# A change to a kernel

A Trainium2 kernel in Tile. Each change is traced through the code before it is run; then its result is given, and at the end why.

## The inputs

From the reference program:

~~~python
D_MODEL = 1024
BATCH = 1
SEQ = 1024
DEPTH = 1
PLE_DIM = 256
D_RG = D_MODEL // 2
RG_BLOCKS = 8
RG_BLOCK = D_RG // RG_BLOCKS
CONV_WIDTH = 4
RG_C = 8.0
D_HG = D_MODEL // 2
HG_HEAD_DIM = 128
HG_HEADS = D_HG // HG_HEAD_DIM
HG_CHUNK = 64
D_MIX = D_RG + D_HG
D_IN = 2 * D_RG + 4 * D_HG
EPS = 1e-6
DEPTH_2 = 2
CHUNK = 64
Q_BLOCK = 128
N_A = DEPTH_2 // 2
N_B = DEPTH_2 - N_A
ALPHA = (2.0 * DEPTH_2) ** 0.25
BETA = (8.0 * DEPTH_2) ** -0.25
A_HEAD_DIM = 64
A_HEADS = D_MODEL // A_HEAD_DIM
LORA_W = 64
LORA_A = 64
LORA_G = 128
GN_EPS = 64e-5
B_HEAD_DIM = 64
B_HEADS = D_MODEL // (2 * B_HEAD_DIM)
SUBLN_EPS = 1e-5
REL_BUCKETS = 32
REL_MAX_DIST = 128
D_FF = 4 * D_MODEL
LN_EPS = 1e-5
_drawn_inputs = setup_inputs
def setup_inputs(seed=0):
    out = dict(first_inputs(seed))
    for name, value in second_inputs(seed + 1).items():
        if name != "x":
            out[name + "_2"] = value
    return out
def setup_inputs(seed=0):
    import zlib
    import numpy as np
    out = dict(_drawn_inputs(seed))
    spreads = {}
    factors = {'rg_ba': 8.0,
     'rg_bx': 7.06,
     'hg_lb': 8.0,
     'ple_norm_w': 3.186,
     'b_ple_gate': 3.121,
     'a_w1_2': 8.0,
     'a_w2_2': 8.0,
     'a_a0_2': 7.095,
     'a_k_k_2': 6.255,
     'a_k_a_2': 5.414,
     'a_lnx_g_2': 5.913,
     'a_lnx_b_2': 8.0,
     'b_subln_g_2': 5.21}
    for name, (base, spread) in spreads.items():
        noise = np.random.default_rng([zlib.crc32(name.encode()), seed]).standard_normal(out[name].shape)
        drawn = base * np.exp(spread * noise) if base else spread * noise
        out[name] = __import__('jax').numpy.asarray(drawn.astype(out[name].dtype))
    for name, factor in factors.items():
        out[name] = (out[name] * factor).astype(out[name].dtype)
    return out
~~~

## The kernel

This version passes the check below. Parts that the changes do not touch are left out, as marked.

~~~python
import math
from contextlib import ExitStack
import concourse.bass as bass
from concourse import mybir
F32 = mybir.dt.float32
F32R = mybir.dt.float32r
I32 = mybir.dt.int32
AF = mybir.ActivationFunctionType
ALU = mybir.AluOpType
AX = mybir.AxisListType
PSUM = bass.MemoryType.PSUM
DRAM = bass.MemoryType.DRAM
# ... lines 13 to 37 left out
        self.a, self.na, self.b, self.n, self.at = a, na, b, na + nb, {}
# ... lines 39 to 42 left out
        self.at[tag] = i + 1
        return (self.a if i % self.n < self.na else self.b).tile(shape, dtype, tag=tag, **kw)
class Net:
# ... lines 46 to 50 left out
    def pool(self, ctx, name, bufs, side="left", space=None):
# ... lines 52 to 83 left out
        hi = wp.tile([P, nk, n], F32R, tag="wh", name="wh")
        lo = wp.tile([P, nk, n], F32R, tag="wl", name="wl")
# ... lines 86 to 90 left out
                raw = wp.tile([P, kk, width], F32, tag="wr", name="wr", bufs=self.wraw)
# ... lines 92 to 96 left out
    def mm3(self, ps, wl, xr, ks, first=True, last=True):
        nc = self.nc
        n = len(ks)
        for i, k in enumerate(ks):
            ah, al = wl(k)
            bh, bl = xr(k)
# ... lines 103 to 111 left out
            ps = pp.tile([P, 512], F32, tag="ax", name="psT", bufs=self.axb)
# ... lines 113 to 149 left out
    def stage1(self, yh, yl):
        nc, t = self.nc, self.t
        with ExitStack() as ctx:
# ... lines 153 to 158 left out
            with ExitStack() as c2:
                xp = self.pool(c2, "x1", 2)
                nw = self.rowvec(xp, t["norm_mix_w"][0], "nmw")
                for h in range(2):
                    ssq = xp.tile([P, 4], F32, name="ssq")
                    xs = []
                    for i in range(4):
# ... lines 166 to 170 left out
                        xs.append(x)
# ... lines 172 to 174 left out
                    for i in range(4):
                        m = 4 * h + i
                        self.stt(xs[i], xs[i], rs[:, i : i + 1], nw, ALU.mult, ALU.mult)
                        def put(g, ps, m=m):
                            self.split(uh[:, 4 * g : 4 * g + 4, cols(m)], ul[:, 4 * g : 4 * g + 4, cols(m)], ps)
                        self.tok_to_feat(pp, xs[i], put)
# ... lines 181 to 293 left out
            pr = pp.tile([P, 512], F32, tag="ax", name="pr")
            nc.tensor.matmul(out=pr, lhsT=self.gw["rg_wa"][:, j], rhs=y, start=True, stop=True)
            pi = pp.tile([P, 512], F32, tag="ax", name="pi")
# ... lines 297 to 368 left out
            pv = pp.tile([P, 512], F32, tag="ax", name="pv")
# ... lines 370 to 390 left out
            pk = pp.tile([P, 512], F32, tag="ax", name="pk")
# ... lines 392 to 395 left out
            psc = pp.tile([P, 512], F32, tag="ax", name="psc")
# ... lines 397 to 403 left out
            pds = [pp.tile([P, 512], F32, tag="ax", name="pd") for b in range(2)]
# ... lines 405 to 417 left out
            po = pp.tile([P, 512], F32, tag="ax", name="po")
# ... lines 419 to 437 left out
            py = pp.tile([P, 512], F32, tag="ax", name="py")
# ... lines 439 to 457 left out
            pt = ep.tile([P, 2, T], F32, name="pt")
# ... lines 459 to 461 left out
                ps = pp.tile([P, 512], F32, tag="ax", name="psp")
# ... lines 463 to 536 left out
    def stage3a(self, cx, xf, abd, vd, wkv):
        nc, t = self.nc, self.t
        with ExitStack() as ctx:
# ... lines 540 to 544 left out
            kp = self.pool(ctx, "ks", NK)
# ... lines 546 to 562 left out
                raw = wp.tile([P, D], F32, tag="wr", name="lraw", bufs=2)[:48]
# ... lines 564 to 567 left out
                    raw = wp.tile([P, D], F32, tag="wr", name="lraw", bufs=2)
# ... lines 569 to 581 left out
                    m = mp.tile([P, 2, H2], F32R, tag="lm", name="lm")
# ... lines 583 to 588 left out
                raw = wp.tile([P, NK, n], F32, tag="wr", name="lraw", bufs=2)
                nc.sync.dma_start(out=raw, in_=t[nm][0].rearrange("(k p) f -> p k f", p=P))
                wh = wp.tile([P, NK, P], F32R, tag="lwh", name="lwh", bufs=1)
# ... lines 592 to 601 left out
            def steps_mix(i, h, dst):
                return [lambda k=k: dst.append(mix1(i, k, h, "m")) for k in range(NK)]
            def unit_v(nh, q):
                return self.unit(wp, t["a_w_v_2"][0], 2 * q * P, 2, [512 * nh], 512)
            def steps_v(h, xv, first=None):
                t0 = h * H2
                st = {"w": first}
                def step(nh, q):
                    if q == 0:
                        st["ps"] = [pp.tile([P, 512], F32, tag="ax", name="psv") for _ in range(4)]
                    ps = st["ps"]
                    wh, wl = st.pop("w", None) or unit_v(nh, q)
                    for m in range(4):
                        self.mm3(
                            ps[m],
                            lambda k: (xv[2 * q + k][0][:, cols(m)], xv[2 * q + k][1][:, cols(m)]),
                            lambda k: (wh[:, k], wl[:, k]), range(2), q == 0, q == 3,
                        )
                        if q == 3:
                            v = wk.tile([P, 512], F32, tag="wk", name="v")
                            v3 = v.rearrange("p (b j n) -> p b j n", b=2, n=64)
                            nc.scalar.copy(out=v3, in_=ps[m].rearrange("p (j b n) -> p b j n", b=2, n=64))
                            nc.sync.dma_start(
                                out=vd[t0 + m * P : t0 + m * P + P, :, 256 * nh : 256 * nh + 256],
                                in_=v.rearrange("p (b x) -> p b x", b=2),
                            )
                return [lambda nh=nh, q=q: step(nh, q) for nh in range(2) for q in range(4)]
# ... lines 629 to 633 left out
            def steps_k(xk, ks, n16):
                st = {}
                def step(f):
                    if f == 0:
                        st["pn"] = pp.tile([P, 512], F32, tag="lo", name="pn", bufs=1)[:48]
                    pn = st["pn"]
                    p = dense("a_w_k_2", f, xk)
                    kr = kp.tile([P, 512], F32, tag="kr", name="kr")
                    nc.scalar.copy(out=kr, in_=p)
                    sq = wk.tile([P, 512], F32, tag="wk", name="sq")
                    self.act(sq, p, AF.Square, scale=self.vec["a_k_k_2"][:, f : f + 1])
                    w = self.heads[:, 14 - 2 * f : 62 - 2 * f]
                    nc.tensor.matmul(out=pn, lhsT=w, rhs=sq, start=f == 0, stop=f == NK - 1)
                    ks.append(kr)
                    if f == NK - 1:
                        s, y, a = (wk.tile([P, 512], F32, tag="wk", name=n)[:48] for n in ("s16", "y16", "a16"))
                        self.ts(s, pn, 1e-24, ALU.max)
                        self.newton(y, a, s)
                        yr = lp.tile([48, 512], F32R, tag="n16", name="n16")
                        nc.scalar.copy(out=yr, in_=y)
                        self.tt(yr[32:48], y[32:48], yr[32:48].bitcast(F32), ALU.subtract)
                        n16.append(yr)
                return [lambda f=f: step(f) for f in range(NK)]
            def steps_wa(h, out):
                st = {}
                def step(i, k):
                    if k == 0:
                        st["ps"] = pp.tile([P, 512], F32, tag="lo", name="psl", bufs=1)
                        st["w"] = lora_w(("a_w1_2", "a_a1_2")[i], 64)
                    ps = st["ps"]
                    lora1(ps, st["w"], (1, 4)[i], h, k, k == 0, k == NK - 1)
                    if k == NK - 1:
                        x = wk.tile([P, H2], F32, tag="wk", name="sx")
                        self.act(x, ps, (AF.Tanh, AF.Copy)[i])
                        xh = lp.tile([P, H2], F32R, tag=f"th{i}", name="th")
                        if i == 0:
                            out.append(lp.tile([P, H2], F32R, tag="tl", name="tl"))
                        out.append(xh)
                        r = slice(64 * i, 64 * i + 64)
                        nc.scalar.copy(out=xh, in_=x)
                        self.tt(out[0][r], x[r], xh[r].bitcast(F32), ALU.subtract)
                return [lambda i=i, k=k: step(i, k) for i in range(2) for k in range(NK)]
            def steps_g(h):
                st = {}
                def step(k):
                    if k == 0:
                        st["ps"] = pp.tile([P, 512], F32, tag="lo", name="psl", bufs=1)
                        st["w"] = lora_w("a_g1_2", 128)
                    lora1(st["ps"], st["w"], 5, h, k, k == 0, k == NK - 1)
                    if k == NK - 1:
                        g = wk.tile([P, H2], F32, tag="wk", name="g")
                        self.sigmoid(g, st["ps"])
                        self.split(self.sgh[:, half(h)], self.sgl[:, half(h)], g)
                return [lambda k=k: step(k) for k in range(NK)]
            def steps_r(h, xr, ks, n16, la):
                tail = []
                def step(f):
                    if f < NK:
                        ps = self.time_mix_pe(pp, f, n16[0], la, cst)
                        pr = dense("a_w_r_2", f, xr)
                    if len(tail) > 1 or f >= NK:
                        self.time_mix_bonus(pp, *tail.pop(0))
                    if f < NK:
                        tail.append(self.time_mix(wk, mp, f, h, pr, ks[f], ps, cst, abd))
                return [lambda f=f: step(f) for f in range(NK + 2)]
            def weave(main, *sides):
                for i, s in enumerate(main):
                    for sd in sides:
                        for z in sd[len(sd) * i // len(main) : len(sd) * (i + 1) // len(main)]:
                            z()
                    s()
            def solves(q):
                kw = {"tag": "mm", "bufs": 3} if q else {"tag": "ax"}
                s = w.solve(q, lambda name: pp.tile([P, 512], F32, name=name, **kw))
                return s["scores"] + s["start"] + s["subs"] + s["finish"]
            xs = {"k": [], "v": []}
            first = unit_v(0, 0)
            weave(steps_mix(3, 0, xs["v"]))
            consts()
            ks, n16, la, xr = [], [], [], []
            weave(steps_v(0, xs["v"], first), steps_mix(2, 0, xs["k"]), steps_wa(0, la))
            weave(steps_k(xs["k"], ks, n16), steps_mix(0, 0, xr), steps_g(0))
            cx.close()
            w = wkv()
            xs = {"k": [], "v": []}
            mixes = steps_mix(2, 1, xs["k"])
            weave(steps_r(0, xr, ks, n16, la), mixes[:3])
# ... lines 721 to 728 stand in the diff
        self.ts(y.bitcast(I32), x.bitcast(I32), -0.5, ALU.mult, MAGIC, ALU.add)
        for _ in range(3):
            self.tt(a, x, y, ALU.mult)
            self.stt(a, a, -0.5, y, ALU.mult, ALU.mult)
            self.stt(y, a, 1.5, y, ALU.add, ALU.mult)
    def time_mix_pe(self, pp, f, n16, la, cst):
        nc = self.nc
        tl = la[0]
        ps = []
        for b in range(2):
            r = slice(64 * b, 64 * b + 64)
            w = cst["w2"][b]
            p = pp.tile([P, 512], F32, tag="ax", name="psl2")
            nc.tensor.matmul(out=p, lhsT=w[:, cols(f)], rhs=la[1 + b], start=True, stop=False)
            nc.tensor.matmul(out=p, lhsT=w[r, cols(f)], rhs=tl[r], start=False, stop=True)
            ps.append(p)
        pn = pp.tile([P, 512], F32, tag="ax", name="pnb")
        nc.tensor.matmul(out=pn, lhsT=cst["b48"][:, f], rhs=n16, start=True, stop=True)
        return ps[0], ps[1], pn
    def time_mix(self, wk, mp, f, h, pr, kr, ps, cst, abd):
        nc = self.nc
        pw, pa, pn = ps
        hv = cst["hv"]
        def tmp(name):
            return wk.tile([P, 512], F32, tag="wk", name=name)
        def v3(x):
            return x.rearrange("p (c n) -> p c n", n=64)
        fc = slice(f, f + 1)
        sg = tmp("sg")
        self.sigmoid(sg, pw, hv[:, 0, fc])
        ta = tmp("ta")
        self.act(ta, pa, AF.Tanh, scale=0.5, bias=hv[:, 1, fc])
        kk = tmp("kk")
        self.stt(kk, kr, self.vec["a_k_k_2"][:, fc], pn, ALU.mult, ALU.mult)
        cs = tmp("cs")
        art = wk.tile([P, 8, 2, 64], F32, tag="ab", name="art", bufs=2)
        bkt = mp.tile([P, 2, H2], F32R, tag="lm", name="bkt").bitcast(F32)
        bkt = bkt.rearrange("p a b -> p (a b)").rearrange("p (c a x) -> p c a x", a=2, x=64)
        nc.vector.tensor_tensor_scan(out=cs, data0=self.scan, data1=sg, initial=0.0, op0=ALU.mult, op1=ALU.add)
        pt = wk.tile([P, 8, 65], F32, tag="pt", name="pt", bufs=2)
        nc.gpsimd.memset(pt[:, :, 0:1], 1.0)
        self.act(pt[:, :, 1:65], v3(cs), AF.Exp, scale=-WDEC)
        ip = sg
        self.act(ip, cs, AF.Exp, scale=WDEC)
        nc.scalar.copy(out=self.pc[:, f, 8 * h : 8 * h + 8], in_=pt[:, :, 64])
        aa, rr, bb, kt = art[:, :, 0], art[:, :, 1], bkt[:, :, 0], bkt[:, :, 1]
        self.tt(aa, v3(kk), pt[:, :, 0:64], ALU.mult)
        self.stt(kk, ta, 1.0, kk, ALU.add, ALU.mult)
        self.act(ta, ta, AF.Identity, scale=hv[:, 2, fc], bias=hv[:, 3, fc])
        self.stt(bb, v3(kk), -0.5, v3(ip), ALU.mult, ALU.mult)
        self.tt(ta, kr, ta, ALU.mult)
        self.tt(kt, v3(ta), v3(ip), ALU.mult)
        self.tt(rr, v3(pr), pt[:, :, 1:65], ALU.mult)
        pd = ip
        self.tt(v3(pd), rr, kt, ALU.mult)
        for n, x in enumerate((art, bkt)):
            nc.sync.dma_start(out=abd[n, f * P : f * P + P, 8 * h : 8 * h + 8], in_=x)
        return f, h, pd, cst
    def time_mix_bonus(self, pp, f, h, pd, cst):
        nc = self.nc
        pb = pp.tile([P, 512], F32, tag="ax", name="pb")
        for m in range(4):
            nc.tensor.matmul(out=pb[:, 2 * m : 2 * m + 2], lhsT=pd[:, cols(m)], rhs=cst["rk"][:, f], start=True, stop=True)
        nc.scalar.copy(
            out=self.bonus[:, 4 * h : 4 * h + 4, 2 * f : 2 * f + 2], in_=pb[:, 0:8].rearrange("p (m n) -> p m n", n=2)
        )
    def stage3b(self, abd, vd, yod, wkv):
        nc, t = self.nc, self.t
        NC, GQ = T // 64, wkv.GQ
        with ExitStack() as ctx:
            mp = [self.pool(ctx, "merge0", 1), None]
            gps = [None] + [self.pool(ctx, f"grp{i}", 1) for i in (1, 2)]
            wkv.op = self.pool(ctx, "off", 2)
            gps[0] = self.pool(ctx, "grp0", 1)
            gp = self.pool(ctx, "grp", 2)
            mp[1] = self.pool(ctx, "merge1", 1)
            qp = self.pool(ctx, "seq", 2)
            gn = self.pool(ctx, "gn", 1)
            ep = self.pool(ctx, "epi", 2)
            lp = self.pool(ctx, "lnx", 1)
# ... lines 809 to 882 left out
        lo, hi = slice(0, 64), slice(64, 128)
# ... lines 884 to 1058 left out
    def tail(self, fx, wa, srcd, pre, pd, w, resd, ln1, w1, w2, ln2, outd, feats):
# ... lines 1060 to 1064 left out
        with ExitStack() as ctx:
# ... lines 1066 to 1072 left out
            wp = Ring(wa, 3, self.pool(ctx, "wmb", 2), 2)
# ... lines 1074 to 1176 left out
        lm = sp.tile([P, 256], F32, name="lm")
# ... lines 1178 to 1208 left out
    def attention(self, ctx, cx, fx, wa, pd, stripd, kqd, fxd, w, resd):
        nc, t = self.nc, self.t
        xh, xl = fx
        with ExitStack() as c2:
# ... lines 1213 to 1222 left out
            def project(u, h, pool, tag):
                src, d, sc = ((t["b_w_kv_2"], 0, 1.0), (t["b_w_q_2"][0], 2, 0.125))[u // 8]
                r = slice(u % 8 * P, u % 8 * P + P)
                if h == 0:
                    ws[u] = self.unit(wa, src, 0, NK, [r.start], P)
# ... lines 1228 to 1240 left out
            def value(p, m):
                if m == 0:
                    vst["u"] = [self.unit(wa, t["b_w_kv_2"], H2 * n, 4, [D + 256 * p], 256) for n in range(2)]
# ... lines 1244 to 1303 left out
            def part(q, m):
                if m == 0:
                    wst["u"] = self.unit(wa, w, 0, 4, [256 * q], 256)
# ... lines 1307 to 1317 left out
        lo, hi = slice(0, 64), slice(64, 128)
# ... lines 1319 to 1389 left out
                pt = ek.tile([P, NT, P], F32, tag="pt", name="pt")
# ... lines 1391 to 1451 left out
    def run(self, out):
# ... lines 1453 to 1488 left out
        wa = self.pool(ctx, "wma", 3)
        c4 = ExitStack()
        fx = self.feat_pool(c4)
        self.tail(
            fx, wa, yod, None, None, t["a_w_o_2"][0], x1d, (lng[0, 0], lnb[0, 0]),
# ... lines 1494 to 1496 left out
        fx, X = self.attention(ctx, c4, fx, wa, pd, stripd, kqd, fxd, t["b_w_o_2"][0], x3d)
        self.tail(
            fx, wa, None, X, pd, t["b_w_o_2"][0], x3d, (lng[1, 0], lnb[1, 0]),
# ... lines 1500 to 1507 left out
        self.lo = (slice(0, 32), slice(64, 96))
# ... lines 1509 to 1513 left out
        keys, lo, hi = self.keys, self.lo, self.hi
# ... lines 1515 to 1551 left out
            X = sp.tile([P, 32, 32], F32, tag="sx", name="sx")[:nb]
# ... lines 1553 to 1577 left out
        nc, lo, hi, GQ = self.nc, self.lo, self.hi, self.GQ
# ... lines 1579 to 1588 left out
        nc, lo, hi = self.nc, self.lo, self.hi
# ... lines 1590 to 1619 left out
    same = (i[:, None] // 64) == (i[None, :] // 64)
# ... lines 1621 to 1660 left out
~~~

## The check

Each version is built for the chip and then run in the instruction-level simulator with its race detector on. The run must end, and the outputs must be finite and agree with the reference within bounds. A version can fail by a data race, a semaphore race, a deadlock, NaN or inf, wrong values, a read of memory that it has not written, or a refusal by the build. The simulator fills memory that was never written with NaN and refuses most reads of bytes that still belong to an earlier tile. Tile gives a tile its slot at its first write; tiles of one tag take their slots in the order in which the code first writes them, while other ready work may be reordered; a deadlock over slots is found when the kernel is built.

## Change 1, to the kernel above

~~~diff
--- before.py
+++ after.py
@@ -721,8 +721,9 @@
             for z in mixes[3:]:
                 z()
             ks, n16, la, xr = [], [], [], []
+            wa, no = steps_wa(1, la), lambda: None
             weave(steps_k(xs["k"], ks, n16), steps_mix(3, 1, xs["v"]), steps_g(1), solves(0))
-            weave(steps_v(1, xs["v"]), steps_mix(0, 1, xr), steps_wa(1, la), [lambda: None] * 40 + solves(1))
+            weave(steps_v(1, xs["v"]), steps_mix(0, 1, xr), wa, solves(1))
             weave(steps_r(1, xr, ks, n16, la))
         return w
     def newton(self, y, a, x):
~~~

### Trace

1. The diff has two edits. The first adds `wa, no = steps_wa(1, la), lambda: None` before the `steps_k` weave; it touches only Python names. The second puts `wa` in the `steps_v(1, ...)` weave, where `steps_wa(1, la)` stood, and drops the pad `[lambda: None] * 40` from in front of `solves(1)`. Tags in reach include `ax` (psv), `lo` (psl), `mm` with bufs 3 (solve), `wk`, `th0`, `th1`, `tl`.

2. Does the added line parse as intended? The right side is a tuple of two: the list, and a lambda whose body is `None`. So `wa` is the list of steps and `no` a function. No printed line reads `no`. The names `w` and `ks` are not rebound. Whether left-out lines of `stage3a` use a `wa` of their own cannot be seen; the printed signature `stage3a(self, cx, xf, abd, vd, wkv)` has none.

3. Does the early call emit anything? `steps_wa` makes `st = {}`, defines `step`, and returns `[lambda i=i, k=k: step(i, k) ...]`. The `pp.tile` and `lora_w` calls are inside `step`, reached at k == 0. So nothing is allocated or written early, and the slots of `lo`, `tl` and `th0` are taken only when the weave calls the lambdas.

4. Which `la` does it capture? `ks, n16, la, xr = [], [], [], []` comes directly above the new line, and nothing rebinds `la` between there and `weave(steps_r(1, xr, ks, n16, la))`. It is one list object. After the 16 steps it holds tl, th0, th1, in the order that `la[0]` and `la[1 + b]` need. `out[0][r]` at i = 0 finds tl, since it is appended before xh.

5. Trips of the weave: main is `steps_v`, 8 steps. `steps_wa` has 2*8 = 16, so the slice is 2i : 2i+2, from 0:2 at i = 0 through 8:10 at i = 4 to 14:16 at i = 7. `steps_mix(0, 1, xr)` has 8, one each. With L solve steps the slice is L*i//8 : L*(i+1)//8, which starts at 0 and ends at L. No step is lost or repeated, and order within the list stays. Before, the first 40 of 40+L entries were empty, so the solve began later. Now it begins at i = 0.

6. Is the data of the second solve ready earlier? It reads what `time_mix` stored through `abd[n, ..., 8 * h : 8 * h + 8]`. The only writes before this weave are those of `steps_r(0, ...)`, h = 0, all of which are issued before `solves(0)`. `steps_r(1)` comes after the weave in both versions. So the set of writes before the solve is the same with or without the pad, and removing it moves the solve past no producer. The semaphores for these DMAs come from the tracked reads and writes.

7. Is the second solve now mixed with the first? `solves(0)` is a side of the `steps_k` weave, and its last slice ends at its full length before the next `weave` call. `solves(1)` is evaluated as an argument of the second weave, so even Python work in `w.solve(1, ...)` follows all of the first solve. The order between the two solves stands.

8. Can PSUM slots form a cycle? `steps_v` holds four `ax` tiles from q = 0 to q = 3, twice. Had the solve used `ax`, starting it between them could matter, but `kw = {"tag": "mm", "bufs": 3} if q else {"tag": "ax"}` gives q = 1 the `mm` tag. In this weave `steps_wa` asks for `lo`, `steps_v` for `ax`, and the mix steps show no PSUM tile. So only the solve draws on `mm`. Its own order of `mm` tiles is unchanged, since nothing comes between them under that tag.

9. SBUF slots: `steps_v` takes `v` from `wk` and frees it by its DMA; sx and psl rotate through `wk` and `lo` in the same relative order as before. The solve takes `sx` from its pool `sp`. No printed solve tile is drawn from `wk` or `lp`. The solve body is mostly left out, so a shared tag there cannot be excluded by the print.

10. Space and banks: no tag, bufs, shape or pool changes, so both totals stand. The accumulation groups of psv, psl and the solve are in different live tiles, hence different banks; interleaving their matmuls clears no other group's has_written bits, which the Trainium skill's PSUM page ties to the bank and quadrant written.

11. Weighing: the first edit only builds closures early; the second only starts an independent chain sooner. The riskiest access is the solve's use of `mm` banks while the four `ax` accumulators are open; the `kw` line in `solves` closes it. What remains is an unseen tag shared inside the solve that could turn the new interleaving into a slot deadlock. The forecast is that the version passes.

Verdict before the run: it passes the check (chance of passing: 93 in 100).

### Result

The version passed the check.

## Why change 1 passed

A near version deadlocked:

~~~text
DeadlockException: Deadlock detected!
Tile pt_8652 (needed by I-8653, InstMemset from kernel.py::770) is waiting for a slot of tag 'pt' (without tag= or offset=, a tile's tag is its name) of pool 'wk3b' (bufs=2); all of that tag's slots are held by pt_8516, pt_8581.
Tile psl_7564 (needed by I-7577, InstMatmult from kernel.py::103) is waiting for a slot of tag 'lo' of pool 'ps3None' (bufs=1); all of that tag's slots are held by pn_7299.
Tile lwh_7879 (needed by I-7881, InstTensorCopy from kernel.py::70) is waiting for a slot of tag 'lwh' (without tag= or offset=, a tile's tag is its name) of pool 'w3' (bufs=1); all of that tag's slots are held by lwh_7567.
[cut]
~~~

From that version to this one:

~~~diff
--- before.py
+++ after.py
@@ -723,6 +723,6 @@
             ks, n16, la, xr = [], [], [], []
             wa, no = steps_wa(1, la), lambda: None
-            weave(steps_k(xs["k"], ks, n16), steps_mix(3, 1, xs["v"]), wa, solves(0))
-            weave(steps_v(1, xs["v"]), steps_mix(0, 1, xr), steps_g(1), [no] * 20 + solves(1))
+            weave(steps_k(xs["k"], ks, n16), steps_mix(3, 1, xs["v"]), steps_g(1), solves(0))
+            weave(steps_v(1, xs["v"]), steps_mix(0, 1, xr), wa, solves(1))
             weave(steps_r(1, xr, ks, n16, la))
         return w
~~~

The change could most easily have broken over tag `lo`, with `bufs=1`. `steps_k` opens `pn` there at f == 0 and reads it only at f == 7. `steps_wa` needs two `psl` tiles there in turn. The line `weave(steps_v(1, xs["v"]), steps_mix(0, 1, xr), wa, solves(1))` keeps `wa` beside `steps_v`, whose PSUM tiles are `ax`, so no `lo` accumulator spans the loop.

The near version put `wa` beside `steps_k`. Sides run before the main step, two `wa` steps per trip, so the order is first psl, pn, second psl (main trip 4). The message says psl_7564 waits for `lo`, held by pn_7299. The link that closes the cycle is likely tag `wk`: the second `sx` comes on trip 7 before the `sq` of f == 7. That `sq` waits its turn behind `sx`, `sx` needs the second psl, psl needs pn freed, and pn needs that `sq`. The cut message does not print this link. The waits on lwh and pt look like followers.

`steps_g` has a single psl, opened before pn, so it never waits for pn. The deciding rules are `bufs=1` in the code and Tile's first-write order within a tag, given with the check.

On a chip. No chip run of this version is shown, and a pass in the simulator leaves that open.

The trace in hindsight. The forecast was right. Step 8 decided it: in the changed weave `steps_wa` asks for `lo`, `steps_v` for `ax`, and the second solve for `mm`. Steps 3, 4 and 5 recount correctly: nothing is emitted early, one `la` list is used, and two of 16 `wa` steps run per trip. The trace did not set psl against `pn`, the other `lo` user, whose span over all eight `steps_k` trips makes the placement of `wa` critical. Steps 9 and 11 left open a tag shared inside the left-out solve body; the pass settles that this interleaving builds without a slot deadlock. Step 2 rested on left-out lines for another use of `wa`, also settled for the check.

To carry over. When side steps are moved between interleaved loops, list the tags with one slot and check whether the main loop holds such a tile across all its trips while a side needs a second one of that tag, with another shared tag's first-write order able to close the cycle.
